# Wider rows for the split activation buffer B, with the per-head output moved into the work buffer and a smaller arena

A Trainium2 kernel in raw Bass, reviewed for correctness before it was run.

## The reference

~~~python
import math
import jax, jax.numpy as jnp
from jax import lax
import numpy as np
D_MODEL = 2048
BATCH = 1
SEQ = 256
DEPTH = 1
CHUNK = 64
Q_BLOCK = 128
MIX_WIDTH = D_MODEL
DIFF_HEADS = 4
DIFF_QK_DIM = 128
DIFF_V_DIM = 2 * DIFF_QK_DIM
DIFF_WIDTH = DIFF_HEADS * DIFF_V_DIM
GMLP_CHUNK = 128
GMLP_GROUPS = 8
GMLP_GROUP_DIM = 128
GMLP_WIDTH = GMLP_GROUPS * GMLP_GROUP_DIM
IN_DIM = 3 * DIFF_HEADS * 2 * DIFF_QK_DIM // 2 * 2 // 2 * 1 + 0
IN_DIM = 2 * (DIFF_HEADS * 2 * DIFF_QK_DIM) + DIFF_WIDTH + 2 * GMLP_WIDTH
NUM_BUCKETS = 32
MAX_DISTANCE = 128
FFN_HIDDEN = ((8 * D_MODEL // 3 + 255) // 256) * 256
PLE_DIM = 256
EPS = 1e-6
NEG_INF = -1e30
def rms_norm(x, g):
    x32 = x.astype(jnp.float32)
    y = x32 * lax.rsqrt(jnp.mean(x32 * x32, axis=-1, keepdims=True) + EPS)
    return (y * g.astype(jnp.float32)).astype(x.dtype)
def layer_norm(x, g, b):
    x32 = x.astype(jnp.float32)
    mu = jnp.mean(x32, axis=-1, keepdims=True)
    xc = x32 - mu
    y = xc * lax.rsqrt(jnp.mean(xc * xc, axis=-1, keepdims=True) + EPS)
    return (y * g.astype(jnp.float32) + b.astype(jnp.float32)).astype(x.dtype)
def t5_bucket(rel):
    half = NUM_BUCKETS // 2
    max_exact = half // 2
    ret = jnp.where(rel > 0, half, 0)
    n = jnp.abs(rel)
    nf = jnp.maximum(n, 1).astype(jnp.float32)
    large = max_exact + (jnp.log(nf / max_exact) / math.log(MAX_DISTANCE / max_exact)
                         * (half - max_exact)).astype(jnp.int32)
    large = jnp.minimum(large, half - 1)
    return ret + jnp.where(n < max_exact, n, large)
def diff_attention(q, k, v, lam, rel_bias):
    seq = q.shape[1]
    scale = DIFF_QK_DIM ** -0.5
    outs = []
    for blk in range(seq // Q_BLOCK):
        q0, q1 = blk * Q_BLOCK, (blk + 1) * Q_BLOCK
        qb, kb, vb = q[:, q0:q1], k[:, :q1], v[:, :q1]
        qpos = jnp.arange(q0, q1, dtype=jnp.int32)
        kpos = jnp.arange(q1, dtype=jnp.int32)
        logits = jnp.einsum('bqhmd,bkhmd->bhmqk', qb, kb).astype(jnp.float32) * scale
        bias = rel_bias[t5_bucket(kpos[None, :] - qpos[:, None])]
        bias = jnp.transpose(bias, (2, 0, 1)).astype(jnp.float32)
        mask = (kpos[None, :] // CHUNK) <= (qpos[:, None] // CHUNK)
        logits = jnp.where(mask, logits + bias[None, :, None], NEG_INF)
        probs = jax.nn.softmax(logits, axis=-1)
        attn = probs[:, :, 0] - lam * probs[:, :, 1]
        outs.append(jnp.einsum('bhqk,bkhe->bqhe', attn.astype(v.dtype), vb))
    return jnp.concatenate(outs, axis=1)
def gmlp_spatial_gate(u, vg, ln_g, ln_b, ws, bs):
    bsz, seq, _ = u.shape
    nb = seq // GMLP_CHUNK
    vn = layer_norm(vg, ln_g, ln_b).reshape(bsz, nb, GMLP_CHUNK, GMLP_GROUPS, GMLP_GROUP_DIM)
    pos = jnp.arange(GMLP_CHUNK)
    mask = (pos[None, :] // CHUNK) <= (pos[:, None] // CHUNK)
    ws_m = jnp.where(mask[None], ws, jnp.zeros_like(ws))
    s = jnp.einsum('gij,bnjgc->bnigc', ws_m, vn) + jnp.transpose(bs)[None, None, :, :, None]
    out = u.reshape(bsz, nb, GMLP_CHUNK, GMLP_GROUPS, GMLP_GROUP_DIM) * s
    return out.reshape(bsz, seq, GMLP_WIDTH)
def first_inputs(seed: int = 0) -> dict:
    key = jax.random.key(seed)
    ks = jax.random.split(key, 24)
    f32 = jnp.float32
    nrm = lambda k, shape, s: jax.random.normal(k, shape, f32) * s
    gain = lambda k, shape: 1.0 + 0.05 * jax.random.normal(k, shape, f32)
    return {
        "x": jax.random.normal(ks[0], (BATCH, SEQ, D_MODEL), f32),
        "p": jax.random.normal(ks[1], (DEPTH, BATCH, SEQ, PLE_DIM), f32),
        "w_in": nrm(ks[2], (DEPTH, D_MODEL, IN_DIM), D_MODEL ** -0.5),
        "w_out": nrm(ks[3], (DEPTH, MIX_WIDTH, D_MODEL), MIX_WIDTH ** -0.5),
        "attn_norm_g": gain(ks[4], (DEPTH, D_MODEL)),
        "ffn_norm_g": gain(ks[5], (DEPTH, D_MODEL)),
        "final_norm_g": gain(ks[6], (D_MODEL,)),
        "lambda_q1": nrm(ks[7], (DEPTH, DIFF_QK_DIM), 0.1),
        "lambda_k1": nrm(ks[8], (DEPTH, DIFF_QK_DIM), 0.1),
        "lambda_q2": nrm(ks[9], (DEPTH, DIFF_QK_DIM), 0.1),
        "lambda_k2": nrm(ks[10], (DEPTH, DIFF_QK_DIM), 0.1),
        "subln_g": gain(ks[11], (DEPTH, DIFF_V_DIM)),
        "rel_bias": nrm(ks[12], (NUM_BUCKETS, DIFF_HEADS), 0.2),
        "gmlp_ln_g": gain(ks[13], (DEPTH, GMLP_WIDTH)),
        "gmlp_ln_b": nrm(ks[14], (DEPTH, GMLP_WIDTH), 0.02),
        "gmlp_ws": nrm(ks[15], (DEPTH, GMLP_GROUPS, GMLP_CHUNK, GMLP_CHUNK), GMLP_CHUNK ** -0.5),
        "gmlp_b": gain(ks[16], (DEPTH, GMLP_GROUPS, GMLP_CHUNK)),
        "ffn_w1": nrm(ks[17], (DEPTH, D_MODEL, FFN_HIDDEN), D_MODEL ** -0.5),
        "ffn_w3": nrm(ks[18], (DEPTH, D_MODEL, FFN_HIDDEN), D_MODEL ** -0.5),
        "ffn_w2": nrm(ks[19], (DEPTH, FFN_HIDDEN, D_MODEL), FFN_HIDDEN ** -0.5),
        "pl_w_up": nrm(ks[20], (DEPTH, PLE_DIM, D_MODEL), PLE_DIM ** -0.5),
        "pl_w_gate": nrm(ks[21], (DEPTH, D_MODEL, D_MODEL), D_MODEL ** -0.5),
    }
def first_block(x, p, w_in, w_out, attn_norm_g, ffn_norm_g, final_norm_g,
              lambda_q1, lambda_k1, lambda_q2, lambda_k2, subln_g, rel_bias,
              gmlp_ln_g, gmlp_ln_b, gmlp_ws, gmlp_b, ffn_w1, ffn_w3, ffn_w2,
              pl_w_up, pl_w_gate):
    bsz, seq, _ = x.shape
    qk_cols = DIFF_HEADS * 2 * DIFF_QK_DIM
    splits = [qk_cols, 2 * qk_cols, 2 * qk_cols + DIFF_WIDTH,
              2 * qk_cols + DIFF_WIDTH + GMLP_WIDTH]
    h = x
    for i in range(DEPTH):
        a = rms_norm(h, attn_norm_g[i])
        z = a @ w_in[i]
        zq, zk, zv, zu, zg = jnp.split(z, splits, axis=-1)
        q = zq.reshape(bsz, seq, DIFF_HEADS, 2, DIFF_QK_DIM)
        k = zk.reshape(bsz, seq, DIFF_HEADS, 2, DIFF_QK_DIM)
        v = zv.reshape(bsz, seq, DIFF_HEADS, DIFF_V_DIM)
        lam_init = 0.8 - 0.6 * math.exp(-0.3 * i)
        lam = (jnp.exp(jnp.sum(lambda_q1[i].astype(jnp.float32) * lambda_k1[i].astype(jnp.float32)))
               - jnp.exp(jnp.sum(lambda_q2[i].astype(jnp.float32) * lambda_k2[i].astype(jnp.float32)))
               + lam_init)
        o_diff = diff_attention(q, k, v, lam, rel_bias)
        o_diff = rms_norm(o_diff, subln_g[i]) * (1.0 - lam_init)
        o_diff = o_diff.reshape(bsz, seq, DIFF_WIDTH)
        o_gmlp = gmlp_spatial_gate(jax.nn.gelu(zu), jax.nn.gelu(zg),
                                   gmlp_ln_g[i], gmlp_ln_b[i], gmlp_ws[i], gmlp_b[i])
        mixed = jnp.concatenate([o_diff.astype(h.dtype), o_gmlp.astype(h.dtype)], axis=-1)
        h = h + mixed @ w_out[i]
        f = rms_norm(h, ffn_norm_g[i])
        h = h + (jax.nn.silu(f @ ffn_w1[i]) * (f @ ffn_w3[i])) @ ffn_w2[i]
        h = h + (p[i] @ pl_w_up[i]) * jax.nn.sigmoid(h @ pl_w_gate[i])
    return rms_norm(h, final_norm_g)
N_META = 16
POOL_WIDTH = D_MODEL
POOL_WINDOWS = (2, 4, 8, 16)
N_POOL_GROUPS = len(POOL_WINDOWS)
POOL_GROUP = POOL_WIDTH // N_POOL_GROUPS
CONV_WIDTH = D_MODEL
CONV_K = 3
N_BRANCHES = 2
FFN_HIDDEN_2 = ((8 * D_MODEL // 3 + 255) // 256) * 256
IN_PROJ_WIDTH = POOL_WIDTH + 3 * CONV_WIDTH + N_BRANCHES * D_MODEL
def rms_norm_2(x, g):
    xf = x.astype(jnp.float32)
    y = xf * lax.rsqrt(jnp.mean(xf * xf, axis=-1, keepdims=True) + EPS)
    return (y * g.astype(jnp.float32)).astype(x.dtype)
def causal_multiscale_pool(u):
    b, l, _ = u.shape
    ug = u.reshape(b, l, N_POOL_GROUPS, POOL_GROUP).astype(jnp.float32)
    c = jnp.concatenate([jnp.zeros((b, 1, N_POOL_GROUPS, POOL_GROUP), jnp.float32),
                         jnp.cumsum(ug, axis=1)], axis=1)
    t1 = jnp.arange(1, l + 1, dtype=jnp.float32)
    outs = []
    for gi, w in enumerate(POOL_WINDOWS):
        cg = c[:, :, gi]
        c_lag = jnp.pad(cg, ((0, 0), (w - 1, 0), (0, 0)))[:, :l]
        win_sum = cg[:, 1:] - c_lag
        count = jnp.minimum(t1, jnp.float32(w))[None, :, None]
        outs.append(win_sum / count - ug[:, :, gi])
    return jnp.stack(outs, axis=2).astype(u.dtype)
def causal_depthwise_conv(v, w):
    l = v.shape[1]
    vp = jnp.pad(v, ((0, 0), (CONV_K - 1, 0), (0, 0)))
    return sum(w[k][None, None, :] * vp[:, k:k + l] for k in range(CONV_K))
def second_inputs(seed: int = 0) -> dict:
    key = jax.random.key(seed)
    ks = jax.random.split(key, 16)
    f32 = jnp.float32
    nrm = lambda k, shape, scale: jax.random.normal(k, shape, f32) * scale
    return {
        "x": nrm(ks[0], (BATCH, SEQ, D_MODEL), 1.0),
        "meta_tokens": nrm(ks[1], (N_META, D_MODEL), 1.0),
        "norm_mix_g": 1.0 + nrm(ks[2], (D_MODEL,), 0.02),
        "w_in": nrm(ks[3], (D_MODEL, IN_PROJ_WIDTH), D_MODEL ** -0.5),
        "b_gate": nrm(ks[4], (N_BRANCHES * D_MODEL,), 0.02),
        "pool_w": nrm(ks[5], (N_POOL_GROUPS, POOL_GROUP, POOL_GROUP), POOL_GROUP ** -0.5),
        "pool_scale": 1.0 + nrm(ks[6], (POOL_WIDTH,), 0.02),
        "conv_w": nrm(ks[7], (CONV_K, CONV_WIDTH), CONV_K ** -0.5),
        "conv_out_w": nrm(ks[8], (CONV_WIDTH, D_MODEL), CONV_WIDTH ** -0.5),
        "w_o": nrm(ks[9], (D_MODEL, D_MODEL), D_MODEL ** -0.5),
        "norm_ffn_g": 1.0 + nrm(ks[10], (D_MODEL,), 0.02),
        "w_gate_up": nrm(ks[11], (D_MODEL, 2 * FFN_HIDDEN_2), D_MODEL ** -0.5),
        "w_down": nrm(ks[12], (FFN_HIDDEN_2, D_MODEL), FFN_HIDDEN_2 ** -0.5),
        "norm_final_g": 1.0 + nrm(ks[13], (D_MODEL,), 0.02),
    }
def second_block(x, meta_tokens, norm_mix_g, w_in, b_gate, pool_w, pool_scale, conv_w,
              conv_out_w, w_o, norm_ffn_g, w_gate_up, w_down, norm_final_g):
    b = x.shape[0]
    meta = jnp.broadcast_to(meta_tokens[None].astype(x.dtype), (b, N_META, D_MODEL))
    h = jnp.concatenate([meta, x], axis=1)
    splits = np.cumsum([POOL_WIDTH, CONV_WIDTH, CONV_WIDTH, CONV_WIDTH, D_MODEL]).tolist()
    for _ in range(DEPTH):
        hn = rms_norm_2(h, norm_mix_g)
        proj = hn @ w_in
        u, gb_in, gc_in, v_in, ga_lin, gbr_lin = jnp.split(proj, splits, axis=-1)
        pooled = causal_multiscale_pool(u)
        y_a = jnp.einsum("blgc,gcd->blgd", pooled, pool_w).reshape(b, -1, POOL_WIDTH)
        y_a = y_a * pool_scale
        y_b = (gb_in * causal_depthwise_conv(gc_in * v_in, conv_w)) @ conv_out_w
        gates = jax.nn.sigmoid(jnp.concatenate([ga_lin, gbr_lin], axis=-1) + b_gate)
        g_a, g_b = jnp.split(gates, 2, axis=-1)
        h = h + (g_a * y_a + g_b * y_b) @ w_o
        hn = rms_norm_2(h, norm_ffn_g)
        gate, up = jnp.split(hn @ w_gate_up, 2, axis=-1)
        h = h + (jax.nn.silu(gate) * up) @ w_down
    out = rms_norm_2(h, norm_final_g)
    return out[:, N_META:]
def setup_inputs(seed=0):
    out = dict(first_inputs(seed))
    for name, value in second_inputs(seed + 1).items():
        if name != "x":
            out[name + "_2"] = value
    return out
def reference(
    x, p, w_in, w_out, attn_norm_g, ffn_norm_g, final_norm_g, lambda_q1, lambda_k1, lambda_q2,
    lambda_k2, subln_g, rel_bias, gmlp_ln_g, gmlp_ln_b, gmlp_ws, gmlp_b, ffn_w1, ffn_w3, ffn_w2,
    pl_w_up, pl_w_gate, meta_tokens_2, norm_mix_g_2, w_in_2, b_gate_2, pool_w_2, pool_scale_2,
    conv_w_2, conv_out_w_2, w_o_2, norm_ffn_g_2, w_gate_up_2, w_down_2, norm_final_g_2,
):
    x = first_block(
        x, p, w_in, w_out, attn_norm_g, ffn_norm_g, final_norm_g, lambda_q1, lambda_k1,
        lambda_q2, lambda_k2, subln_g, rel_bias, gmlp_ln_g, gmlp_ln_b, gmlp_ws, gmlp_b, ffn_w1,
        ffn_w3, ffn_w2, pl_w_up, pl_w_gate,
    )
    return second_block(
        x, meta_tokens_2, norm_mix_g_2, w_in_2, b_gate_2, pool_w_2, pool_scale_2, conv_w_2,
        conv_out_w_2, w_o_2, norm_ffn_g_2, w_gate_up_2, w_down_2, norm_final_g_2,
    )
_drawn_inputs = setup_inputs
def setup_inputs(seed=0):
    import zlib
    import numpy as np
    out = dict(_drawn_inputs(seed))
    spreads = {}
    factors = {'lambda_k1': 2.957,
     'lambda_q2': 2.884,
     'gmlp_ln_b': 7.168,
     'norm_mix_g_2': 2.977,
     'b_gate_2': 8.0,
     'pool_scale_2': 30.933,
     'norm_ffn_g_2': 14.984,
     'norm_final_g_2': 7.719}
    for name, (base, spread) in spreads.items():
        noise = np.random.default_rng([zlib.crc32(name.encode()), seed]).standard_normal(out[name].shape)
        drawn = base * np.exp(spread * noise) if base else spread * noise
        out[name] = __import__('jax').numpy.asarray(drawn.astype(out[name].dtype))
    for name, factor in factors.items():
        out[name] = (out[name] * factor).astype(out[name].dtype)
    return out
~~~

## The kernel before

This version passed the check below.

Parts that the change does not touch are left out, as marked.

~~~python
import math
from contextlib import ExitStack
import numpy as np
import concourse.bass as bass
from concourse import mybir
ALU = mybir.AluOpType
ACT = mybir.ActivationFunctionType
AXX = mybir.AxisListType.X
F32 = mybir.dt.float32
F32R = mybir.dt.float32r
P = 128
D = 2048
T = 256
META = 16
TM = META + T
KT = D // P
GC = 512
MT = GC // P
HID = 5632
HEADS = 4
CHUNK = 64
EPS = 1e-6
QSCALE = 128 ** -0.5
LAM_INIT = 0.8 - 0.6 * math.exp(-0.3 * 0)
NEG = -1e30
LINE = 512
WINDOWS = (2, 4, 8, 16)
VT0 = META - 2
TV = TM - VT0
RAWS = 4
RING = 4
AHEAD = 3
V1 = {"attn": 0, "ffn": 16, "fin": 32, "mix2": 48, "ffn2": 64, "subln": 80}
V2 = {"bgate": 0, "pscale": 32, "conv": 48}
V1N, V2N = 82, 96
class Segment:
    def __init__(self, name, turns, kinds, pieces, reads, loads, peel=0):
        self.name, self.turns, self.kinds, self.pieces = name, turns, kinds, pieces
        self.reads = reads
        self.loads = loads
        self.peel = peel
        self.per_turn = pieces * len(kinds)
def schedule():
    s = []
    def add(*a, **k):
        s.append(Segment(*a, **k))
    def pair(w, col, row=0):
        return [(w, row, col, 2 * GC), (w, row, col + GC, 2 * GC)]
    add("v", 1, ["v"] * 2, 8, ("A", "token", 0), pair("w_in", 2048))
    add("qk", 2, ["qk"] * 2, 8, ("A", "halves", 0), pair("w_in", 0), peel=2)
    add("g", 1, ["g"] * 2, 8, ("A", "token", 0), pair("w_in", 4096))
    add("u", 1, ["u"] * 2, 8, ("A", "packed", 0), pair("w_in", 3072))
    add("out", 2, ["res_ffn"] * 2, 8, ("B", "halves", 4), pair("w_out", 0), peel=1)
    n = ffn(add, "f1", 12, ("ffn_w1", 0), ("ffn_w3", 0), "ffn_w2", ["part", "part", "res_gate"], "halves")
    add("plup", 1, ["plup"] * 4, 1, ("PT", "halves", 0), [("pl_w_up", 0, GC * g, 0) for g in range(4)])
    add("plgate", 2, ["plgate"] * 2, 8, ("A", "halves", n - 4), pair("pl_w_gate", 0))
    m, n = n, n + 4
    add("ga", 2, ["ga"] * 2, 8, ("B", "wide_halves", m), pair("w_in_2", 8192), peel=1)
    add("u2", 1, ["u2"] * 4, 8, ("B", "wide", m), [("w_in_2", 0, GC * g, 0) for g in range(4)])
    add("pool", 1, ["pool"] * 4, 2, ("A", "halves", n), [("pool_w_2", GC * g, 0, 0) for g in range(4)])
    n += 4
    add("conv", 2, ["cv", "cg", "cb"] * 2, 8, ("B", "conv", m),
        [("w_in_2", 0, c + GC * g, 2 * GC) for g in range(2) for c in (6144, 4096, 2048)])
    add("gbr", 2, ["gbr"] * 2, 8, ("B", "wide_halves", m), pair("w_in_2", 10240))
    add("cout", 2, ["cout"] * 2, 8, ("A", "halves", n), pair("conv_out_w_2", 0))
    n += 4
    add("wo", 2, ["res_ffn2"] * 2, 8, ("B", "halves", n), pair("w_o_2", 0))
    n += 4
    ffn(add, "f2", n + 4, ("w_gate_up_2", 0), ("w_gate_up_2", HID), "w_down_2", ["tpart", "tpart", "tlast"], "token")
    g = p = 0
    for x in s:
        x.g0, x.p0 = g, p
        g += x.turns * len(x.kinds)
        p += x.turns * x.per_turn
# ... lines 75 to 85 left out
PER = {
# ... lines 87 to 91 left out
MORE = {"res_ffn": 2, "res_ffn2": 2, "part": 1, "res_gate": 1, "gate": 1, "up": 1, "plgate": 3, "ga": 1, "gbr": 1,
        "cg": 1, "cb": 1, "cout": 1, "u2": 2, "cv": 0}
SQUARED = {"res_ffn", "res_ffn2", "plgate"}
SIDE = {
# ... lines 96 to 111 left out
        self.sem, self.n, self.turn, self.per = sem, 0, None, 0
    def mark(self, ins):
        ins.then_inc(self.sem, 1)
        self.n += 1
    def skip(self, k=1):
        self.n += k
    def now(self):
        return self.n if self.turn is None else self.turn * self.per + self.n
def turns_of(eng, seg, tallies, run, lead=0):
    per = [sum(PER.get(kind, (0,) * 5)[i] for kind in seg.kinds) for i in range(5)]
    whole = seg.turns if seg.turns == 1 else min(seg.turns, max(seg.peel, lead))
    for t in range(whole):
        run(t, t)
    left = seg.turns - whole
    if left == 1:
        run(whole, whole)
    elif left > 1:
        start = {i: t.n for i, t in tallies.items()}
        with eng.Fori(whole, seg.turns) as turn:
            for i, t in tallies.items():
                t.turn, t.per, t.n = turn, per[i], start[i] - whole * per[i]
            run(turn, None)
        for i, t in tallies.items():
            moved = t.n - (start[i] - whole * per[i])
            assert moved == per[i], (seg.name, seg.kinds, i, moved, per[i])
            t.turn, t.n = None, start[i] + left * per[i]
def bass_two_blocks(nc, ins, out):
    SEGS, TOTAL = schedule()
    with ExitStack() as ctx:
        def sem(name):
            return ctx.enter_context(nc.semaphore(name))
        def sb(name, shape, dt=F32):
            return ctx.enter_context(nc.sbuf_tensor(name, shape, dt))
        def overlay(**shapes):
            with ExitStack() as own:
                return [own.enter_context(nc.sbuf_tensor(n, s[0], s[1])) if isinstance(s, tuple) else
                        own.enter_context(nc.sbuf_tensor(n, s, F32)) for n, s in shapes.items()]
        raw = sb("raw", [P, RAWS, 4, GC])
        hi = sb("hi", [P, RING, 2, GC], F32R)
        lo = sb("lo", [P, RING, 2, GC], F32R)
        A = sb("A", [P, KT, 2 * T], F32R)
        line, _, = overlay(line=[P, HEADS, LINE], pad_line=[P, 1])
        _, ln_rows = overlay(pad_ln=[P, 4 * 2 * TM], ln_rows=[P, 2, 1024])
        _, qk = overlay(pad_qk=[P, 8 * 2 * TM], qk=[P, 16, T])
        _, xtok = overlay(pad_x=[P, 8 * 2 * TM], xtok=[P, 2, D])
        B = sb("B", [P, KT, 2 * TM], F32R)
        h = sb("h", [P, KT, T])
        pb_copy = sb("pb_copy", [P, MT, T])
        work = sb("work", [P, MT, T])
        ident = sb("ident", [P, P])
        ones = sb("ones", [P, P])
        vec1 = sb("vec1", [P, V1N])
        vec2 = sb("vec2", [P, V2N])
        small = sb("small", [P, 64])
        r_row = sb("r_row", [P, TM])
        r_fin = sb("r_fin", [P, T])
        sumsq = sb("sumsq", [P, 2, T])
        tiny = sb("tiny", [P, 2, TM])
        rstd_meta = sb("rstd_meta", [P, META])
        metaT = sb("metaT", [P, KT, META])
        p_in = sb("p_in", [P, 2, T])
        V, U, Gt, bias, wsT, bs_row, probs, probsT, o_head = overlay(
            V=[P, 2, 1024], U=[P, 8, T], Gt=[P, 2, 1024], bias=[P, HEADS, T], wsT=[P, 8, P], bs_row=[P, 8, P],
            probs=[P, 2, 3 * P], probsT=[P, 3 * P], o_head=[P, 2, T])
        _, relb_in, meta_in, vin1, vin2, relb, onehot, lamv, rb = overlay(
            v_skip=[P, 2048 - 8], relb_in=[32, HEADS], meta_in=[META, D], vin1=[V1N, P], vin2=[V2N, P], relb=[32, HEADS, P],
            onehot=[32, LINE], lamv=[P, 4, P], rb=[P, 2, P])
        _, ws_in = overlay(ws_skip=[P, 2 * 1024 + 2048 + 2048 + 1024 + 1024 + 1024], ws_in=[P, 8, P])
        silu_s, UP, PT = overlay(silu_s=[P, MT, T], UP=[P, KT, T], PT=([P, 2, 2 * T], F32R))
        G1, G2 = overlay(G1=[P, KT, T], G2=[P, KT, T])
        _, win_a, win_b, win_c = overlay(g1_a=[P, KT * T], win_a=[P, MT, TM], win_b=[P, MT, TM], win_c=[P, MT, TM])
        _, cvv, cvg, cvo = overlay(g1_b=[P, KT * T], cvv=[P, MT, TV], cvg=[P, MT, TV], cvo=[P, MT, T])
        _, HT, gfin_row = overlay(silu_b=[P, MT * T], HT=[P, 2, D], gfin_row=[P, D])
        sb("arena", [P, 10900])
        ps = ctx.enter_context(nc.psum_tensor("ps", [P, 8, 512], F32))
        skew = nc.dram_tensor("skewed_lines", [HEADS, P, LINE + 1], F32, kind="Internal").ap()
        raw_landed = [sem(f"raw_landed{i}") for i in range(RAWS)]
        hi_ready, lo_ready, pieces_used = sem("hi_ready"), sem("lo_ready"), sem("pieces_used")
        copied = sem("second_accumulators_copied")
        psum_free = sem("psum_free")
        act_ready = sem("act_ready")
        v_step, s_step = sem("v_step"), sem("s_step")
        to_act, to_dve = sem("to_act"), sem("to_dve")
        v_to_pe, s_to_pe, pe_done = sem("v_to_pe"), sem("s_to_pe"), sem("pe_done")
        consts_set, vecs_landed, early_landed = sem("consts_set"), sem("vecs_landed"), sem("early_landed")
        gmlp_normed = sem("gmlp_normed")
        left_scaled, right_scaled = sem("left_scaled"), sem("right_scaled")
        x_landed = [sem(f"x_landed{i}") for i in range(2)]
        skew_written, bias_landed, late_landed, stored = (
            sem("skew_written"), sem("bias_landed"), sem("late_landed"), sem("stored"))
        NVECS, NEARLY = 9, 9
        block = ctx.enter_context(nc.Block())
        def gain(name, k):
            v, at = (vec1, V1[name]) if name in V1 else (vec2, V2[name])
            return v[:, bass.ds(k + at, 1)]
        def row_of(r, n):
            return r.unsqueeze(1).to_broadcast([P, n, r.shape[1]])
        def some(buf, k, n, a, b):
            return buf[:, bass.ds(k, n), a:b]
        def by_token(x):
            return x.rearrange("p k t -> p t k")
        R = r_row[:, META:TM]
        V8 = V[:, :, :].rearrange("p a (k t) -> p (a k) t", t=T)
        o_sq = tiny[:, :, 0:T]
        r_tok = small[:, 0:2]
        @block.sync
        def _(sp):
            for name, src in (("attn", ins["attn_norm_g"][0]), ("ffn", ins["ffn_norm_g"][0]), ("fin", ins["final_norm_g"]),
                              ("mix2", ins["norm_mix_g_2"]), ("ffn2", ins["norm_ffn_g_2"]), ("subln", ins["subln_g"][0])):
                n = src.shape[0] // P
                sp.dma_start(vin1[V1[name]:V1[name] + n, :], src.rearrange("(k p) -> k p", p=P)).then_inc(vecs_landed, 16)
            sp.dma_start(vin2[0:32, :], ins["b_gate_2"].rearrange("(k p) -> k p", p=P)).then_inc(vecs_landed, 16)
            sp.dma_start(vin2[32:48, :], ins["pool_scale_2"].rearrange("(k p) -> k p", p=P)).then_inc(vecs_landed, 16)
            sp.dma_start(vin2[48:96, :], ins["conv_w_2"].rearrange("c (k p) -> (c k) p", p=P)).then_inc(vecs_landed, 16)
            for c in range(2):
                sp.dma_start(xtok[:, :, c * 1024:(c + 1) * 1024],
                             ins["x"][0].rearrange("(a p) d -> p a d", p=P)[:, :, c * 1024:(c + 1) * 1024]).then_inc(x_landed[c], 16)
            def small_loads():
                sp.dma_start(relb_in[:, :], ins["rel_bias"]).then_inc(early_landed, 16)
# ... lines 231 to 268 left out
        PLUP = next(s for s in SEGS if s.name == "plup")
# ... lines 270 to 287 left out
        def walk(eng, tallies, split, evacuate, side, last):
            at = {"split": AHEAD}
            for seg in SEGS:
                def run(turn, t):
# ... lines 292 to 298 left out
                    for g, kind in enumerate(seg.kinds):
                        G = turn * len(seg.kinds) + seg.g0 + g
# ... lines 301 to 323 left out
        def _(act):
# ... lines 325 to 357 left out
            def evacuate(kind, G, end, b0, gi, k, more):
# ... lines 359 to 362 left out
                if kind == "g":
                    act.wait_ge(psum_free, G + 1)
                    x = Gt[:, :, gi * GC:(gi + 1) * GC]
                    given.mark(act.activation(x, x, ACT.Gelu_apprx_tanh))
                    return
# ... lines 368 to 372 left out
                if kind == "u2":
# ... lines 374 to 376 left out
                    wait(asked)
                    given.mark(act.activation(some(A, k, 4, 0, T), work[:, :, :], ACT.Copy))
                    ready.skip()
                    return
# ... lines 381 to 404 left out
                elif kind == "gate":
                    asked.skip()
                    wait_alone(asked)
                    given.mark(act.activation(silu_s[:, :, :], work[:, :, :], ACT.Silu))
                elif kind in ("up", "cb", "cout"):
                    asked.skip()
                    wait_alone(asked)
                    given.mark(act.activation(some(A if kind == "cb" else B, k, 4, 0, T), work[:, :, :], ACT.Copy))
                    ready.skip()
                elif kind == "plgate":
                    act.wait_ge(psum_free, G + 1)
                    given.mark(act.activation(pb_copy[:, :, :], work[:, :, :], ACT.Sigmoid))
                    more()
                    asked.skip()
                    wait_alone(asked)
                    given.mark(act.activation(work[:, :, :], some(h, k, 4, 0, T), ACT.Square))
                    more()
                    asked.skip()
                    wait_alone(asked)
                    given.mark(act.activation(pb_copy[:, :, :], some(h, k, 4, 0, T), ACT.Square))
                    given.mark(high_parts(B, k, META, lambda i: some(h, k + i, 1, 0, T), "mix2"))
                    ready.skip()
                elif kind in ("ga", "gbr"):
                    asked.skip()
                    wait_alone(asked)
                    for i in range(MT):
                        last = act.activation((G1 if kind == "ga" else G2)[:, bass.ds(k + i, 1), :], work[:, i:i + 1, :],
                                              ACT.Sigmoid, bias=gain("bgate", k + i + (0 if kind == "ga" else KT)))
                    given.mark(last)
                else:
# ... lines 435 to 441 left out
            def side(step, G, more):
# ... lines 443 to 463 left out
                elif step == "read_bias":
                    act.wait_ge(skew_written, 16)
                    src = bass.AP(tensor=skew.tensor, offset=P - 1, ap=[[LINE, P], [P * (LINE + 1), HEADS], [1, T]])
                    act.dma_start(bias[:, :, :], src).then_inc(bias_landed, 16)
                elif step == "turn_ws":
                    pe_out.skip()
                    asked.skip()
                    wait(asked)
                    given.mark(act.activation(tiny[:, 0, 0:KT * META], metaT[:, :, :].rearrange("p k t -> p (k t)"), ACT.Square))
                    act.wait_ge(pe_done, pe_out.now())
                    act.dma_start(bs_row[:, :, :].rearrange("p g i -> p (g i)"),
                                  ins["gmlp_b"].rearrange("a g i -> a (g i)").to_broadcast([P, 1024])).then_inc(late_landed, 16)
                    act.dma_start(ln_rows[:, 0, :], ins["gmlp_ln_g"].to_broadcast([P, 1024])).then_inc(late_landed, 16)
                    act.dma_start(ln_rows[:, 1, :], ins["gmlp_ln_b"].to_broadcast([P, 1024])).then_inc(late_landed, 16)
                elif step == "meta_rstd":
                    pe_out.skip()
                    rsqrt_start(tiny[:, 0, 0:META], tiny[:, 1, 0:META], rstd_meta[:, :])
                elif step == "lambda":
                    asked.skip()
# ... lines 483 to 503 left out
                elif step == "split_meta":
                    asked.skip()
                    wait(asked)
                    given.mark(act.activation(B[:, :, 0:META], metaT[:, :, :], ACT.Copy))
                elif step == "ffn_rstd":
                    pe_out.skip()
# ... lines 510 to 577 left out
        def _(dve):
# ... lines 579 to 609 left out
            def evacuate(kind, G, end, b0, gi, k, more):
# ... lines 611 to 673 left out
                elif kind == "plgate":
# ... lines 675 to 683 left out
                    wait(given)
                    add_squares(work[:, :, :], 0)
                    for i in range(MT):
                        last = dve.tensor_scalar(some(h, k + i, 1, 0, T), some(h, k + i, 1, 0, T), gain("fin", k + i), None, ALU.mult)
# ... lines 688 to 693 left out
                    wait(given)
                    ready.mark(low_parts(B, k, META, lambda i: some(h, k + i, 1, 0, T), "mix2"))
                elif kind == "u2":
                    dve.wait_ge(pieces_used, end)
                    dve.tensor_tensor(win_a[:, :, :], ps[:, b0:b0 + 4, 0:TM], row_of(r_row[:, :], MT), ALU.mult).then_inc(psum_free, 1)
                    dve.wait_ge(psum_free, G + 1)
                    more()
                    w, cur, nxt = WINDOWS[gi], win_a, win_b
                    d = 1
                    while d < w:
                        step(dve.tensor_tensor(nxt[:, :, 2 * d - 1:TM], cur[:, :, 2 * d - 1:TM], cur[:, :, d - 1:TM - d], ALU.add))
                        cur, nxt = nxt, win_c if nxt is win_b else win_b
                        d *= 2
                    wait(given)
                    hand(dve.scalar_tensor_tensor(out=work[:, :, :], in0=cur[:, :, META:TM], scalar=1.0 / w,
                                                  in1=win_a[:, :, META:TM], op0=ALU.mult, op1=ALU.subtract))
                    more()
                    finish_split(A, k)
                elif kind == "pool":
                    add_halves(G, b0, work[:, :, :])
                    for i in range(MT):
                        last = dve.scalar_tensor_tensor(out=G1[:, k + i, :], in0=work[:, i, :], scalar=gain("pscale", k + i),
                                                        in1=G1[:, k + i, :], op0=ALU.mult, op1=ALU.mult)
                    step(last)
                elif kind in ("cv", "cg"):
                    dve.wait_ge(pieces_used, end)
                    to = cvv if kind == "cv" else cvg
                    dve.tensor_tensor(to[:, :, :], ps[:, b0:b0 + 4, 0:TV], row_of(r_row[:, VT0:TM], MT), ALU.mult).then_inc(psum_free, 1)
                    if kind == "cg":
                        dve.wait_ge(psum_free, G + 1)
                        step(dve.tensor_tensor(cvg[:, :, :], cvg[:, :, :], cvv[:, :, :], ALU.mult))
                        more()
                        for tap in range(3):
                            for i in range(MT):
                                c = gain("conv", k + i + tap * KT)
                                x = cvg[:, i, tap:tap + T]
                                last = (dve.tensor_scalar(cvo[:, i, :], x, c, None, ALU.mult) if tap == 0 else
# ... lines 731 to 748 left out
            def finish_split(buf, k):
                given.skip()
                wait(given)
                ready.mark(dve.tensor_tensor(some(buf, k, 4, T, 2 * T), work[:, :, :], some(buf, k, 4, 0, T), ALU.subtract))
            def rsqrt(var, mid, r, src, scale, meanwhile=lambda: None):
                hand(dve.tensor_scalar(var, src, scale, EPS, ALU.mult, ALU.add))
# ... lines 755 to 762 left out
            def side(what, G, more):
# ... lines 764 to 782 left out
                elif what == "read_bias":
                    dve.wait_ge(bias_landed, 16)
                    step(dve.memset(bias[0:CHUNK, :, P + CHUNK:2 * P], NEG))
                elif what == "turn_ws":
                    pe_out.skip()
                    wait(pe_out)
                    step(dve.tensor_copy(wsT[:, :, :], ps[:, 2:4, :].rearrange("p b (g i) -> p (b g) i", i=P)))
                    step(dve.memset(wsT[CHUNK:P, :, 0:CHUNK], 0.0))
                    hand(dve.tensor_copy(metaT[:, :, :], ps[:, 6, 0:KT * META].rearrange("p (k t) -> p k t", k=KT)))
                    given.skip()
                elif what == "meta_rstd":
                    wait(given)
                    pe_in.mark(dve.tensor_reduce(tiny[:, 1, 0:META], tiny[:, 0, 0:KT * META].rearrange("p (k t) -> p t k", k=KT),
                                                 AXX, ALU.add))
                    pe_out.skip()
                    wait(pe_out)
                    step(rsqrt(tiny[:, 0, 0:META], tiny[:, 1, 0:META], rstd_meta[:, :], ps[:, 7, 0:META], 1.0 / D))
                    pe_in.mark(dve.tensor_copy(r_row[:, 0:META], rstd_meta[:, :]))
                elif what == "lambda":
                    for j in range(2):
# ... lines 803 to 809 left out
                elif what == "layer_norm":
                    wait(given)
                    stats = r_fin[:, :]
                    for a in range(2):
                        for b in range(2):
                            last = dve.bn_stats(stats[:, 12 * a + 6 * b:12 * a + 6 * b + 6], Gt[:, a, b * GC:(b + 1) * GC])
                        step(last)
                    for a in range(2):
# ... lines 818 to 821 left out
                    for a in range(2):
                        last = dve.tensor_scalar(Gt[:, a, :], Gt[:, a, :], small[:, 26 + 2 * a:27 + 2 * a], small[:, 32 + a:33 + a],
                                                 ALU.subtract, ALU.mult)
                    step(last)
                    more()
                    step(dve.tensor_tensor(Gt[:, :, :], Gt[:, :, :], row_of(ln_rows[:, 0, :], 2), ALU.mult))
                    more()
                    dve.tensor_tensor(Gt[:, :, :], Gt[:, :, :], row_of(ln_rows[:, 1, :], 2), ALU.add).then_inc(gmlp_normed, 1)
                elif what == "spatial":
                    for c in range(2):
                        pe_out.skip()
                        wait(pe_out)
                        last = dve.tensor_tensor(
                            V8[:, 4 * c:4 * c + 4, :].rearrange("p g (n i) -> p g n i", n=2),
                            ps[:, 2 + 4 * c:4 + 4 * c, :].rearrange("p b (g n i) -> p (b g) n i", g=2, n=2),
                            bs_row[:, 4 * c:4 * c + 4, :].unsqueeze(2).to_broadcast([P, 4, 2, P]), ALU.add)
                    pe_in.mark(last)
                elif what == "gate_mix":
# ... lines 840 to 857 left out
                elif what == "split_meta":
                    dve.wait_ge(pieces_used, PLUP.p0)
                    hand(dve.tensor_tensor(metaT[:, :, :], metaT[:, :, :], vec1[:, V1["mix2"]:V1["mix2"] + KT].unsqueeze(2)
                                           .to_broadcast([P, KT, META]), ALU.mult))
                    given.skip()
                    wait(given)
                    step(dve.tensor_tensor(B[:, :, TM:TM + META], metaT[:, :, :], B[:, :, 0:META], ALU.subtract))
                elif what == "ffn_rstd":
                    b = 4 * ((G + 1) % 2)
# ... lines 867 to 887 left out
                else:
                    name, hd = what
                    if name == "scores":
                        pe_out.skip()
                        wait(pe_out)
                        for m in range(2):
                            dve.scalar_tensor_tensor(out=probs[:, m, 0:P], in0=ps[:, 2 + m, 0:P], scalar=QSCALE,
                                                     in1=bias[:, hd, P:2 * P], op0=ALU.mult, op1=ALU.add)
                            last = dve.scalar_tensor_tensor(out=probs[:, m, P:3 * P], in0=ps[:, 2 + m, P:3 * P], scalar=QSCALE,
                                                            in1=bias[:, hd, :], op0=ALU.mult, op1=ALU.add)
                        step(last)
                        dve.tensor_reduce(small[:, 12:14], probs[:, :, 0:P], AXX, ALU.max, negate=True)
                        hand(dve.tensor_reduce(small[:, 14:16], probs[:, :, P:3 * P], AXX, ALU.max, negate=True))
                        more()
                        given.skip()
# ... lines 903 to 905 left out
                        for blk, (a, b) in enumerate(((0, P), (P, 3 * P))):
                            last = dve.tensor_scalar(probs[:, 1, a:b], probs[:, 1, a:b], small[:, 53 + 2 * blk:54 + 2 * blk], None,
                                                     ALU.mult)
                        step(last)
                        for blk, (a, b) in enumerate(((0, P), (P, 3 * P))):
                            last = dve.scalar_tensor_tensor(out=probs[:, 0, a:b], in0=probs[:, 0, a:b],
                                                            scalar=small[:, 22 + 2 * blk:23 + 2 * blk], in1=probs[:, 1, a:b],
                                                            op0=ALU.mult, op1=ALU.add)
                        pe_in.mark(last)
                    elif name == "turn":
                        pe_out.skip()
                    elif name == "pv":
                        pe_out.skip()
                        wait(pe_out)
                        hand(dve.tensor_copy(o_head[:, :, :], ps[:, 7, :].rearrange("p (e t) -> p e t", e=2)))
                    elif name == "head_norm":
                        pe_out.skip()
# ... lines 923 to 925 left out
                        step(rsqrt(tiny[:, 0, 0:T], tiny[:, 1, 0:T], r_fin[:, :], tiny[:, 1, 0:T], 1.0 / 256, more))
                        hand(dve.tensor_tensor(o_head[:, :, :], o_head[:, :, :], row_of(r_fin[:, :], 2), ALU.mult))
                        given.skip()
                        wait(given)
                        for i in range(2):
                            last = dve.scalar_tensor_tensor(out=B[:, 2 * hd + i, T:2 * T], in0=o_head[:, i, :],
                                                            scalar=small[:, 20 + i:21 + i], in1=B[:, 2 * hd + i, 0:T],
                                                            op0=ALU.mult, op1=ALU.subtract)
# ... lines 934 to 965 left out
        def _(pe):
            done, v_in, s_in = Tally(pe_done), Tally(v_to_pe), Tally(s_to_pe)
            def wait(tally):
                pe.wait_ge(tally.sem, tally.now())
            pe.wait_ge(consts_set, 3)
            pe.wait_ge(vecs_landed, 16 * NVECS)
            pe.transpose(ps[:, 7, 0:V1N], vin1[:, :], ident[0:V1N, 0:V1N])
            done.mark(pe.transpose(ps[:, 7, P:P + V2N], vin2[:, :], ident[0:V2N, 0:V2N]))
            for k in range(KT):
                if k % 8 == 0:
                    pe.wait_ge(x_landed[k // 8], 16)
                if k == KT - 2:
                    v_in.skip()
                    wait(v_in)
                for a in range(2):
                    last = pe.transpose(ps[:, k // 2, (k % 2) * T + a * P:(k % 2) * T + (a + 1) * P],
                                        xtok[:, a, k * P:(k + 1) * P], ident[:, :])
                if k % 4 == 3:
                    done.mark(last)
            def high(slot, kk, m):
                return hi[:, slot % RING, kk, m * P:(m + 1) * P]
            def low(slot, kk, m):
                return lo[:, slot % RING, kk, m * P:(m + 1) * P]
            def piece(seg, g, j, slot, b0, gi):
                buf, layout, _ = seg.reads
                X = {"A": A, "B": B, "PT": PT}[buf]
                for kk in range(2):
                    k = 2 * j + kk + (4 * g if seg.name == "pool" else 0)
                    first = j == 0 and kk == 0
                    final = j == seg.pieces - 1 and kk == 1
                    if layout == "token":
                        for a in range(2):
                            Xh, Xl = X[:, k, a * P:(a + 1) * P], X[:, k, T + a * P:T + (a + 1) * P]
                            to = ps[:, b0 + a, :]
                            pe.matmul(to, Xh, hi[:, slot % RING, kk, :], start=first, stop=False)
                            pe.matmul(to, Xh, lo[:, slot % RING, kk, :], start=False, stop=False)
                            last = pe.matmul(to, Xl, hi[:, slot % RING, kk, :], start=False, stop=final)
                        continue
                    for m in range(MT):
                        Wh, Wl = high(slot, kk, m), low(slot, kk, m)
                        if layout in ("halves", "wide_halves") or (layout == "conv" and seg.kinds[g] == "cb"):
                            if layout == "halves":
                                Xh, both, to = X[:, k, 0:T], X[:, k, 0:2 * T], ps[:, b0 + m, :]
                            else:
                                Xh = X[:, k, META:TM]
                                both = X[:, k, :].rearrange("p (s t) -> p s t", s=2)[:, :, META:TM]
                                to = ps[:, b0 + m, :].rearrange("p (s t) -> p s t", s=2)
                            pe.matmul(to, Wh, both, start=first, stop=False)
                            last = pe.matmul(ps[:, b0 + m, 0:T], Wl, Xh, start=False, stop=final)
                        elif layout == "packed":
                            Xh, Xl = X[:, k, 0:T], X[:, k, T:2 * T]
                            to = ps[:, b0 + m // 2, (m % 2) * T:(m % 2 + 1) * T]
                            pe.matmul(to, Wh, Xh, start=first and m % 2 == 0, stop=False, skip_group_check=True)
                            pe.matmul(to, Wh, Xl, start=False, stop=False, skip_group_check=True)
                            last = pe.matmul(to, Wl, Xh, start=False, stop=final, skip_group_check=True)
                        else:
                            t0 = 0 if layout == "wide" else VT0
                            Xh, Xl = X[:, k, t0:TM], X[:, k, TM + t0:2 * TM]
                            to = ps[:, b0 + m, 0:TM - t0]
                            pe.matmul(to, Wh, Xh, start=first, stop=False)
                            pe.matmul(to, Wh, Xl, start=False, stop=False)
                            last = pe.matmul(to, Wl, Xh, start=False, stop=final)
                last.then_inc(pieces_used, 1)
            def side(seg, what, G):
                if what in ("token_squares", "token_rstd", "read_bias", "lambda", "gate_mix", "split_meta"):
                    pass
                elif what == "lines":
                    v_in.skip()
                    wait(v_in)
                    pe.wait_ge(to_act, 4)
                    for hd in range(HEADS):
                        last = pe.matmul(ps[:, (2, 3, 6, 7)[hd], :], relb[:, hd, :], onehot[:, :], start=True, stop=True)
                    done.mark(last)
                elif what == "row_rstd":
                    v_in.skip()
                    wait(v_in)
                    s_in.skip()
                    wait(s_in)
                    for a in range(2):
                        last = pe.matmul(ps[:, 3, a * P:(a + 1) * P], rb[:, a, :], ident[:, :], start=True, stop=True)
                    done.mark(last)
                elif what == "turn_ws":
                    v_in.skip()
                    wait(v_in)
                    for g in range(8):
                        pe.transpose(ps[:, 2 + g // 4, (g % 4) * P:(g % 4 + 1) * P], ws_in[:, g, :], ident[:, :])
                    for k in range(KT):
                        last = pe.transpose(ps[:, 6, k * META:(k + 1) * META], meta_in[:, k * P:(k + 1) * P], ident[0:META, 0:META])
                    done.mark(last)
                elif what == "meta_rstd":
                    v_in.skip()
                    wait(v_in)
                    done.mark(pe.matmul(ps[:, 7, 0:META], ones[:, :], tiny[:, 1, 0:META], start=True, stop=True))
                    v_in.skip()
                elif what == "layer_norm":
                    pass
                elif what == "spatial":
                    pe.wait_ge(gmlp_normed, 1)
                    pe.wait_ge(act_ready, 6)
                    for c in range(2):
                        for g in range(4):
                            for n in range(2):
                                gg = 4 * c + g
                                last = pe.matmul(ps[:, 2 + 4 * c + g // 2, ((g % 2) * 2 + n) * P:((g % 2) * 2 + n + 1) * P],
                                                 Gt[:, n, gg * P:(gg + 1) * P], wsT[:, gg, :], start=True, stop=True)
                        done.mark(last)
                    v_in.skip()
# ... lines 1073 to 1099 left out
                elif isinstance(what, tuple):
# ... lines 1101 to 1111 left out
                    elif name == "turn":
                        wait(v_in)
                        for j in range(3):
                            last = pe.transpose(ps[:, 6, j * P:(j + 1) * P], probs[:, 0, j * P:(j + 1) * P], ident[:, :])
                        done.mark(last)
                    elif name == "pv":
                        s_in.skip()
                        wait(s_in)
                        for e in range(2):
                            c = hd * 256 + e * P
                            pe.matmul(ps[:, 7, e * T:(e + 1) * T], V[:, 0, c:c + P], probsT[:, 0:T], start=True, stop=False)
                            last = pe.matmul(ps[:, 7, e * T + P:(e + 1) * T], V[:, 1, c:c + P], probsT[:, T:3 * P],
                                             start=False, stop=True)
                        done.mark(last)
# ... lines 1126 to 1132 left out
            for seg in SEGS:
                def run(turn, t):
                    for g, kind in enumerate(seg.kinds):
                        G = turn * len(seg.kinds) + seg.g0 + g
# ... lines 1137 to 1162 left out
_INS = ["x", "p", "w_in", "w_out", "attn_norm_g", "ffn_norm_g", "final_norm_g", "lambda_q1", "lambda_k1", "lambda_q2",
# ... lines 1164 to 1166 left out
def kernel(**inputs):
# ... lines 1168 to 1171 left out
    for name in _INS + ["bucket_onehot"]:
        a = np.ascontiguousarray(inputs[name]) if name in inputs else bucket_onehot()
        arrays[f"in_{name}_dram"] = a
        ins[name] = nc.dram_tensor(f"in_{name}_dram", a.shape, mybir.dt.from_np(a.dtype), kind="ExternalInput").ap()
    out = nc.dram_tensor("out_dram", (1, T, D), F32, kind="ExternalOutput").ap()
# ... lines 1177 to 1180 left out
~~~

## The change

The change gives every row of `B` a fixed pitch of `BROW = 576` elements instead of the tight `2 * TM = 544`. The 512 elements per partition that this costs are recovered by keeping `o_head` in the first half of `work`, which the attention steps leave idle, and by trimming the arena to 10368. The two-halves view of a `B` row now slices `0:2 * TM` before the rearrange, so the matmuls read the same columns as before.

~~~diff
--- before.py
+++ after.py
@@ -25,8 +25,9 @@
 NEG = -1e30
 LINE = 512
 WINDOWS = (2, 4, 8, 16)
 VT0 = META - 2
+BROW = 576
 TV = TM - VT0
 RAWS = 4
 RING = 4
 AHEAD = 3
@@ -153,9 +154,9 @@
         line, _, = overlay(line=[P, HEADS, LINE], pad_line=[P, 1])
         _, ln_rows = overlay(pad_ln=[P, 4 * 2 * TM], ln_rows=[P, 2, 1024])
         _, qk = overlay(pad_qk=[P, 8 * 2 * TM], qk=[P, 16, T])
         _, xtok = overlay(pad_x=[P, 8 * 2 * TM], xtok=[P, 2, D])
-        B = sb("B", [P, KT, 2 * TM], F32R)
+        B = sb("B", [P, KT, BROW], F32R)
         h = sb("h", [P, KT, T])
         pb_copy = sb("pb_copy", [P, MT, T])
         work = sb("work", [P, MT, T])
         ident = sb("ident", [P, P])
@@ -169,11 +170,12 @@
         tiny = sb("tiny", [P, 2, TM])
         rstd_meta = sb("rstd_meta", [P, META])
         metaT = sb("metaT", [P, KT, META])
         p_in = sb("p_in", [P, 2, T])
-        V, U, Gt, bias, wsT, bs_row, probs, probsT, o_head = overlay(
+        V, U, Gt, bias, wsT, bs_row, probs, probsT = overlay(
             V=[P, 2, 1024], U=[P, 8, T], Gt=[P, 2, 1024], bias=[P, HEADS, T], wsT=[P, 8, P], bs_row=[P, 8, P],
-            probs=[P, 2, 3 * P], probsT=[P, 3 * P], o_head=[P, 2, T])
+            probs=[P, 2, 3 * P], probsT=[P, 3 * P])
+        o_head = work[:, 0:2, :]
         _, relb_in, meta_in, vin1, vin2, relb, onehot, lamv, rb = overlay(
             v_skip=[P, 2048 - 8], relb_in=[32, HEADS], meta_in=[META, D], vin1=[V1N, P], vin2=[V2N, P], relb=[32, HEADS, P],
             onehot=[32, LINE], lamv=[P, 4, P], rb=[P, 2, P])
         _, ws_in = overlay(ws_skip=[P, 2 * 1024 + 2048 + 2048 + 1024 + 1024 + 1024], ws_in=[P, 8, P])
@@ -181,9 +183,9 @@
         G1, G2 = overlay(G1=[P, KT, T], G2=[P, KT, T])
         _, win_a, win_b, win_c = overlay(g1_a=[P, KT * T], win_a=[P, MT, TM], win_b=[P, MT, TM], win_c=[P, MT, TM])
         _, cvv, cvg, cvo = overlay(g1_b=[P, KT * T], cvv=[P, MT, TV], cvg=[P, MT, TV], cvo=[P, MT, T])
         _, HT, gfin_row = overlay(silu_b=[P, MT * T], HT=[P, 2, D], gfin_row=[P, D])
-        sb("arena", [P, 10900])
+        sb("arena", [P, 10368])
         ps = ctx.enter_context(nc.psum_tensor("ps", [P, 8, 512], F32))
         skew = nc.dram_tensor("skewed_lines", [HEADS, P, LINE + 1], F32, kind="Internal").ap()
         raw_landed = [sem(f"raw_landed{i}") for i in range(RAWS)]
         hi_ready, lo_ready, pieces_used = sem("hi_ready"), sem("lo_ready"), sem("pieces_used")
@@ -1007,9 +1009,9 @@
                             if layout == "halves":
                                 Xh, both, to = X[:, k, 0:T], X[:, k, 0:2 * T], ps[:, b0 + m, :]
                             else:
                                 Xh = X[:, k, META:TM]
-                                both = X[:, k, :].rearrange("p (s t) -> p s t", s=2)[:, :, META:TM]
+                                both = X[:, k, 0:2 * TM].rearrange("p (s t) -> p s t", s=2)[:, :, META:TM]
                                 to = ps[:, b0 + m, :].rearrange("p (s t) -> p s t", s=2)
                             pe.matmul(to, Wh, both, start=first, stop=False)
                             last = pe.matmul(ps[:, b0 + m, 0:T], Wl, Xh, start=False, stop=final)
                         elif layout == "packed":
~~~

## The check

The check is the build for the chip, then a run in the instruction-level simulator with its race detector on. The run must end, and the outputs must be finite and agree with the reference within bounds. The ways it can end:

A. it passes
B. a data race: two accesses to the same memory (SBUF, PSUM or DRAM) that nothing orders, a PSUM bank conflict among them
C. a semaphore race: a wait that different increments can meet, or an increment or clear that is not ordered with a wait and can change what the wait sees
D. deadlock or hang: instructions wait on each other for ever, whether the build finds the cycle, the simulator stops, or the run times out
E. NaN or inf turns up in an output or on the way
F. wrong values: finite, but they differ from the reference by more than the check allows
G. a read of memory that was never written or still holds another tile's data, or an access out of bounds
H. the build refuses the kernel: no space, an operand or instruction that the hardware rules do not allow, or a check of the builder such as low-precision accumulation
I. the chip stops the program with an error

## The review, before the run

**Space.** `B` grows from 8704 to 9216 fp32 per partition and the arena shrinks from 10900 to 10368, so the total falls by 20. The first arena overlay (`V` to `probsT`) sums to exactly 10368. `ws_in` ends at 10240, `G1`/`G2` at 8192, and the window, conv and `HT` overlays below 7400. The visible allocations come to about 53170 fp32, or 212680 bytes. The Trainium skill's SBUF page gives about 208 KiB usable, and this fits.

**Layouts over B.** The wide reads use `X[:, k, TM + t0:2 * TM]`, and `both` is now sliced to 544 before the split, so its access pattern is unchanged. Columns 544:576 are never read in visible code, so there is no uninitialised read. Only `B` uses the wide layouts.

**o_head in work.** The pv step on VectorE writes it, and head_norm reads it on ScalarE and VectorE. VectorE's `wait(given)` precedes its last reads. `g` goes through `Gt` and `spatial` through `V8`, not `work`. The next visible users of `work` come after `B` is complete. `o_head` is now an AP, and `V8` is already indexed that way.

**Overlays beneath B.** These deserve the least trust. Their pads still count in the old pitch (`4 * 2 * TM`, `8 * 2 * TM`), while the rows of `B` moved.

- `line` covers 0..2048. It is finished before `bias` is read back, which is safe.
- `qk` covers 4352..8448. Row 7 of `B` now runs 4032..4544 in its used part, so head 3's low half (4288..4544) lands on `qk[:, 0, 0:192]`. That is head 0's query, read long before and ordered through `pe_done`, so it is harmless. gate_mix already had to follow every score.
- `ln_rows` covers 2176..4224. In the old pitch that began exactly at row 4 (4 × 544), so heads 0 and 1 (rows 0 to 3) could not touch it. Row 3 now starts at 1728. The head_norm write `out=B[:, 2 * hd + i, T:2 * T]` with hd = 1, i = 1 covers 1984..2240. It overlaps 2176..2240, which is `ln_rows[:, 0, 0:64]`, the first 64 layer-norm gains.

**Ordering of that overlap.** `ln_rows` is filled by ScalarE-queue DMAs in turn_ws, signalled by `late_landed`. Layer_norm needs all of `Gt`, hence groups 6 and 7. Heads need `qk`, complete after group 5, and banks 2, 3, 6, 7 are free from group 6. The old layout forced layer_norm ahead of head 2's rows. The row-4 boundary, together with PE's separate waits on `gmlp_normed` and `act_ready` 6 before spatial, suggests heads 0 and 1, then layer_norm, then heads 2 and 3.

In that order head 1 writes bytes that a DMA also writes. The likely place for VectorE's `late_landed` wait is the omitted part of layer_norm, just before `row_of(ln_rows[:, 0, :], 2)`. Nothing visible before head 1 makes VectorE wait for that DMA. `bias_landed` belongs to a different DMA, and sharing a queue does not order completion. The DMA write and the VectorE write are then unordered, which is a data race on SBUF.

If an earlier omitted step had already waited on `late_landed`, the race disappears but the gains are destroyed. On a chip, sixty-four gmlp channels would be scaled by low-part residues near zero. That would be plainly wrong. Only a layer_norm that finishes before head 1's norm makes the overlap harmless. The step table is omitted, so this cannot be excluded.

**Semaphores and numerics.** No mark, skip or wait changes, so tallies and loop increments stay equal. The arithmetic is the same.

A 0.19, B 0.51, C 0.01, D 0.01, E 0.02, F 0.22, G 0.02, H 0.02, I 0.00
Forecast: B

## The result

The version failed with a data race.

~~~text
RaceCondition: Single-core race (core 0)
WRITE(B) without proper synchronization with prior op WRITE(ln_rows) that updates late_landed to 32, but this WRITE only waited on late_landed >= 0. The prior op is SDMA packets on HWDGE queue of Activation (qActDynamicHW) engines 0,1,2,3,4,5,6,7,8,9,10,11,12,13,14,15 (#3 on engine 0).
Prior Instruction I-2169 : ACT DMACopy out=[dt.float32@ln_rows_set:[[2048, 128], [1, 1024]]] in=[dt.float32@in_gmlp_ln_g_dram_set:[[0, 128], [1, 1024]]] queue=qActDynamicHW mode=Copy oob_is_err=True cce_op=AluOpType.bypass single_packet=False ant_dge_precooked=True  update:S[late_landed]+=16
Current Instruction I-5910 : DVE TensorScalarPtr out=[dt.float32r@B_set+1984:[[9216, 128], [1, 256]]] in=[dt.float32@work_set+256:[[1024, 128], [1, 256]], dt.float32@small_set+21:[[64, 128], [1, 1]], dt.float32r@B_set+1728:[[9216, 128], [1, 256]]] op0=AluOpType.mult reverse0=False op1=AluOpType.subtract reverse1=False apply_transpose=False is_tensor_scalar_addr=False is_scalar_tensor_tensor=True is_tensor_tensor_scan=False negate_second_output=False  update:S[act_ready]++1
~~~

## The repair

A later version passed the same check. Against the failing version:

~~~diff
--- before.py
+++ after.py
@@ -146,21 +146,21 @@
         def overlay(**shapes):
             with ExitStack() as own:
                 return [own.enter_context(nc.sbuf_tensor(n, s[0], s[1])) if isinstance(s, tuple) else
                         own.enter_context(nc.sbuf_tensor(n, s, F32)) for n, s in shapes.items()]
         raw = sb("raw", [P, RAWS, 4, GC])
         hi = sb("hi", [P, RING, 2, GC], F32R)
         lo = sb("lo", [P, RING, 2, GC], F32R)
         A = sb("A", [P, KT, 2 * T], F32R)
         line, _, = overlay(line=[P, HEADS, LINE], pad_line=[P, 1])
-        _, ln_rows = overlay(pad_ln=[P, 4 * 2 * TM], ln_rows=[P, 2, 1024])
-        _, qk = overlay(pad_qk=[P, 8 * 2 * TM], qk=[P, 16, T])
-        _, xtok = overlay(pad_x=[P, 8 * 2 * TM], xtok=[P, 2, D])
+        _, ln_rows = overlay(pad_ln=[P, 4 * BROW], ln_rows=[P, 2, 1024])
+        _, qk = overlay(pad_qk=[P, 8 * BROW], qk=[P, 16, T])
+        _, xtok = overlay(pad_x=[P, 8 * BROW], xtok=[P, 2, D])
         B = sb("B", [P, KT, BROW], F32R)
         h = sb("h", [P, KT, T])
         pb_copy = sb("pb_copy", [P, MT, T])
         work = sb("work", [P, MT, T])
         ident = sb("ident", [P, P])
         ones = sb("ones", [P, P])
         vec1 = sb("vec1", [P, V1N])
         vec2 = sb("vec2", [P, V2N])
         small = sb("small", [P, 64])
~~~

## Why

**The fault.** The change sets `B=[P, KT, BROW]` with `BROW = 576`, but three overlays beneath `B` keep pads in the old row length of `2 * TM = 544`. The one that matters here is `overlay(pad_ln=[P, 4 * 2 * TM], ln_rows=[P, 2, 1024])`. An overlay takes its addresses and releases them, so `pad_ln` begins where `B` later begins.

**The arithmetic.** `ln_rows` begins 4 × 544 = 2176 elements into `B` and ends at 4224. With the old pitch, row 4 of `B` also began at 2176, so rows 0 to 3 could not touch it. With the new pitch row 3 begins at 1728, and its low half `T:2 * T` covers 1984..2240. The last 64 elements, 2176..2240, are `ln_rows[:, 0, 0:64]`.

**The message.** The current instruction writes `B_set+1984`, 256 wide, and reads `work_set+256`, `small_set+21` and `B_set+1728`. That is the head_norm statement `out=B[:, 2 * hd + i, T:2 * T]` with hd = 1 and i = 1. The prior instruction is the ScalarE-queue DMA of `gmlp_ln_g`. It is the second of the three DMAs in turn_ws that increment `late_landed`, after `bs_row`, hence "updates late_landed to 32". VectorE's write had "only waited on late_landed >= 0", so nothing ordered it after that DMA.

**More than a missing wait.** The earlier version passed the same race detector, so VectorE's read in `row_of(ln_rows[:, 0, :], 2)` was ordered after the DMA. At head 1's write no such knowledge existed yet, so that read comes later in VectorE's program. The gains are therefore still needed when head 1 writes over them. If the gains land first, 64 of them are overwritten by low parts. If they land last, they overwrite the low parts of tokens 192..255 in row 3. Both orders give wrong data, so a wait on `late_landed` before head 1 would quiet this report but not save the values (not run).

**The repair.** `pad_ln=[P, 4 * BROW]` moves `ln_rows` to 2304..4352. Row 4 of `B` begins at 2304, and row 3's used columns end at 2272. The two accesses are now disjoint, which cures the fault rather than silencing the check. Rows 4 to 7 still share storage with `ln_rows`, as they did in the version that passed.

The `pad_qk` line does not touch the reported pair. It moves `qk` to 4608..8704 and so removes a second overlap: row 7's low half covered 4288..4544, while `qk` began at 4352. The `pad_x` line keeps `xtok` at the same start as `qk`. No visible line ties it to this race.

Moving `o_head` into `work`, trimming `arena` and slicing `0:2 * TM` survive unchanged in the passing version, so they are not the cause. `work` appears in the message only as an input.

**Not settled.** Whether the row 7 overlap with `qk` would have raised a report of its own is not shown. Whether the `pad_ln` line alone would pass is not run. The step table and whatever orders VectorE's read after `late_landed` are in omitted lines; their order is inferred from the message and the earlier pass.

## On a chip

Yes, it would do harm: the code lets head 1's low parts and the layer-norm gains occupy the same 64 elements per partition while both are still needed, so whichever write lands last spoils the other and the output would be wrong; nothing shown suggests that an error would be raised. The Trainium skill's page on DMA bandwidth and descriptors says that only the full completion count shows a transfer has landed, and VectorE had not waited for it. No run on a chip is shown.

## The review in hindsight

The forecast was right, and the deciding step was to recompute the overlay pads against the new pitch: row 3 at 1728, the head 1 write at 1984..2240, and `ln_rows` at 2176. The message shows `B_set+1728` and `B_set+1984`, 256 wide; it names the DMA's target only as `ln_rows_set`, so 2176 comes from the pad. The inference that head 1 runs ahead of layer_norm's read of the gains also held; the message does not show head 0's place.

The review kept F open in case an omitted step had already waited on `late_landed`. The tool's "late_landed >= 0" closes that.

One claim was firmer than its support. The row 7 overlap with `qk[:, 0, 0:192]` was called harmless because that slot is "head 0's query, read long before and ordered through `pe_done`". The lines that fill `qk` and read it are not shown, so the slot's contents and the ordering were assumed. The run stopped earlier and does not decide it, and the repair removes that overlap as well.

## What to carry to other kernels

When a buffer's row pitch changes, recompute every overlay whose pad or offset is counted in rows of that buffer, because a boundary that used to fall on a row edge can move into the middle of a row. For each overlay, set its byte range against the rows written while it is still live. If both contents are needed at once, separate the storage or put the later write after the last read of the earlier content, since a wait on the earlier write alone still leaves that content overwritten.
